# A change to a kernel

A Trainium2 kernel in raw Bass. Each change is traced through the code before it is run; then its result is given, and at the end why.

## The inputs

From the reference program:

~~~python
D_MODEL = 1024
BATCH = 1
SEQ = 256
DEPTH = 2
CHUNK = 64
N_A_LAYERS = DEPTH // 2
N_B_LAYERS = DEPTH - N_A_LAYERS
GMLP_BLOCK = 128
GMLP_WIDTH = D_MODEL
GMLP_GROUPS = 8
GMLP_GROUP_DIM = GMLP_WIDTH // GMLP_GROUPS
N_HEADS = 16
HEAD_DIM = D_MODEL // N_HEADS
LEFT_CHUNKS = 8
BAND = (LEFT_CHUNKS + 1) * CHUNK
PAD = LEFT_CHUNKS * CHUNK
REL_CLIP = 128
REL_SIZE = 2 * REL_CLIP + 1
D_FF = ((8 * D_MODEL // 3 + 127) // 128) * 128
CONV_WIDTH = 3
EPS = 1e-6
NEG_INF = -1e30
PLE_DIM = 256
SB_HEADS = 8
SB_HEAD_DIM = 64
SB_WIDTH = SB_HEADS * SB_HEAD_DIM
RW_HEADS = 8
RW_HEAD_DIM = 64
RW_WIDTH = RW_HEADS * RW_HEAD_DIM
RW_DECAY_LORA = 64
RW_AAA_LORA = 64
RW_GATE_LORA = 160
RW_GN_EPS = 64e-5
RW_IN = 3 * RW_WIDTH + RW_DECAY_LORA + RW_AAA_LORA + RW_GATE_LORA
HYB_IN = 3 * SB_WIDTH + RW_IN
HYB_OUT = SB_WIDTH + RW_WIDTH
MLA_HEADS = 16
MLA_NOPE = 64
MLA_ROPE = 32
MLA_V = 64
MLA_Q_RANK = 384
MLA_KV_RANK = 256
MLA_DOWN = MLA_Q_RANK + MLA_KV_RANK + MLA_ROPE
def setup_inputs(seed=0):
    out = dict(first_inputs(seed))
    for name, value in second_inputs(seed + 1).items():
        if name != "x":
            out[name + "_2"] = value
    return out
def setup_inputs(seed=0):
    import zlib
    import numpy as np
    out = dict(_drawn_inputs(seed))
    spreads = {}
    factors = {'a_v_norm_g': 5.007,
     'a_b_s': 7.592,
     'kv_norm_g': 8.0,
     'b_norm_g': 8.0,
     'f_conv_b': 5.26,
     'ffn_conv_b_2': 8.0,
     'ple_gate_norm_2': 5.866,
     'rw_a0_2': 4.227,
     'rw_k_k_2': 2.999,
     'rw_ln_w_2': 3.168,
     'rw_ln_b_2': 8.0,
     'mla_q_norm_2': 8.0,
     'mla_kv_norm_2': 5.198}
    for name, (base, spread) in spreads.items():
        noise = np.random.default_rng([zlib.crc32(name.encode()), seed]).standard_normal(out[name].shape)
        drawn = base * np.exp(spread * noise) if base else spread * noise
        out[name] = __import__('jax').numpy.asarray(drawn.astype(out[name].dtype))
    for name, factor in factors.items():
        out[name] = (out[name] * factor).astype(out[name].dtype)
    return out
~~~

## The kernel

This version passes the check below. Parts that the changes do not touch are left out, as marked.

~~~python
from contextlib import ExitStack
import numpy as np
import concourse.bass as bass
from concourse import mybir
F32 = mybir.dt.float32
F32R = mybir.dt.float32r
I32 = mybir.dt.int32
ALU = mybir.AluOpType
ACT = mybir.ActivationFunctionType
AX_X = mybir.AxisListType.X
P = 128
T = 256
D = 1024
KD = D // P
FF = 2816
KF = FF // P
PAIRS = KF // 2
# ... lines 18 to 55 left out
EARLY_AT = {n: i for i, n in enumerate(EARLY)}
# ... lines 57 to 60 left out
FOLD_AT = {n: i for i, n in enumerate(FOLDED)}
# ... lines 62 to 91 left out
def build(nc, stream, x_t, vecs, wst, bsp, rel, hyc, w0, lora, mlc, pos, p_t, out):
    with ExitStack() as ctx:
        def sem(name):
            return ctx.enter_context(nc.semaphore(name))
        def sb(name, shape, dt=F32, where=ctx):
            return where.enter_context(nc.sbuf_tensor(name, shape, dt))
# ... lines 98 to 110 left out
        with ExitStack() as ph:
            xt = sb("xt", [P, KD, T], where=ph)
            xA = sb("xA", [P, KD, 2, T], F32R, ph)
            with ExitStack() as f:
                hid = sb("hid", [P, KF, 2, T], F32R, f)
                up_acc = [sb(f"up_acc{i}", [P, 2, T], where=f) for i in range(2)]
# ... lines 117 to 180 left out
        ps = ctx.enter_context(nc.psum_tensor("ps", [P, 8, 512], F32))
        eye, ones = eye_ones[:, 0:P], eye_ones[:, P:2 * P]
        def half(bank, h):
            return ps[:, bank, T * h:T * h + T]
# ... lines 185 to 200 left out
        lo_made = sem("lo_made")
        chunk_used = sem("chunk_used")
# ... lines 203 to 210 left out
        rs_made = sem("rs_made")
        gate_half, tail_sq = sem("gate_half"), sem("tail_sq")
        fin_sq, fin_folded, fin_made, fin_mean, fin_scaled = [
            sem(n) for n in ("fin_sq", "fin_folded", "fin_made", "fin_mean", "fin_scaled")]
        xt_made = sem("xt_made")
        x_hi_made = sem("x_hi_made")
        x_lo_made = sem("x_lo_made")
        raw_hi = sem("raw_hi")
        raw_lo = sem("raw_lo")
        raw_scaled = sem("raw_scaled")
        dve_own = sem("dve_own")
        act_own = sem("act_own")
        up_lin, gate_lin = sem("up_lin"), sem("gate_lin")
# ... lines 224 to 229 stand in the diff
        gm_evac, gm_sums, gm_std, gm_scaled, gm_mixed, gm_masked = [
            sem(n) for n in ("gm_evac", "gm_sums", "gm_std", "gm_scaled", "gm_mixed", "gm_masked")]
        qkv_evac, bias_ready = sem("qkv_evac"), sem("bias_ready")
        bias_landed = sem("bias_landed")
        scored, max_made, exp_made, prob_made, prob_turned, turned_copied, mixed = [
            sem(n) for n in ("scored", "max_made", "exp_made", "prob_made", "prob_turned", "turned_copied", "mixed")]
        o_hi, o_lo = sem("o_hi"), sem("o_lo")
        hy_landed, lora_landed = sem("hy_landed"), sem("lora_landed")
        hy_evac, hy_lin, hy_mixed = sem("hy_evac"), sem("hy_lin"), sem("hy_mixed")
        z_made, log_made, stick_made, after_made, arg_made, w_made, w_masked, sb_mixed, sb_hi, sb_lo = [
            sem(n) for n in ("z_made", "log_made", "stick_made", "after_made", "arg_made", "w_made", "w_masked",
                             "sb_mixed", "sb_hi", "sb_lo")]
# ... lines 242 to 263 left out
        def wait_mat(eng, i, n, but=None):
# ... lines 265 to 280 left out
        class Own:
            def __init__(self, eng, s):
                self.eng, self.s, self.n = eng, s, 0
            def mark(self, ins):
                ins.then_inc(self.s, 1)
                self.n += 1
                return self.n
            def wait(self, n=None):
                self.eng.wait_ge(self.s, self.n if n is None else n)
        class Chunk:
            def __init__(self, first, it=None):
                self.first, self.it, self.slot = first, it, first % RING
            def count(self, more):
                return self.first + more if self.it is None else self.it * RING + (self.first + more)
            def landed(self):
                n = 16 * (self.first // RING + 1)
                return n if self.it is None else self.it * 16 + n
            def ahead(self):
                if self.it is None and self.first + AHEAD >= NCH:
                    return None
                return Chunk(self.first + AHEAD, self.it)
# ... lines 302 to 306 left out
        def wait_up(eng, g):
            if g in ends_chunk:
                eng.wait_ge(chunk_used, ends_chunk[g] + 1)
# ... lines 310 to 312 left out
        def _(sp):
# ... lines 314 to 328 left out
            def load(c):
                sp.wait_ge(lo_made, c + 1 - RING)
# ... lines 331 to 333 left out
            for (first, last), (then, _) in zip(LOOPED, LOOPED[1:]):
                with sp.Fori(first, last) as it:
                    for s in range(RING):
                        sp.wait_ge(lo_made, it * RING + (s + 1 - RING))
                        src = stream[bass.ds(it * RING + s, 1)].rearrange("a p n -> p (a n)")
# ... lines 339 to 346 left out
        def _(pool):
            def add_squares(n):
                pool.wait_ge(sq_made, 4 * n + 2)
                nc.gpsimd.tensor_tensor(xt[:, 0:2, :], xt[:, 0:2, :], xt[:, 2:4, :], ALU.add).then_inc(sq_added, 1)
                if n in FOLDED:
                    pool.wait_ge(sq_made, 4 * n + 3)
                    pool.wait_ge(sq_added, ADDED_BY[n] + 1)
                    nc.gpsimd.tensor_tensor(xt[:, 0:2, :], xt[:, 0:2, :], xt[:, 4:6, :], ALU.add).then_inc(sq_added, 1)
# ... lines 355 to 375 left out
            pool.wait_ge(hid_lo, 3 * PAIRS)
# ... lines 377 to 386 left out
        def _(act):
            own = Own(act, act_own)
            def split_hi(c):
# ... lines 390 to 392 left out
                at_least(act, chunk_used, c.count(1 - RING))
                nc.scalar.activation(w_hi[c.slot][:], raw[c.slot][:], ACT.Copy).then_inc(hi_made, 1)
            def inverse_root(dst, sums, width, made):
                own.mark(nc.scalar.activation(dst, sums, ACT.Ln, bias=col("eps"), scale=1.0 / width))
                own.wait()
# ... lines 398 to 415 left out
            def root_norm(n):
                act.wait_ge(ss_summed, n + 1)
                inverse_root(rs[:], half(4, 0), D, rs_made)
# ... lines 419 to 433 left out
            def ffn(f, n):
                c0, base, both = C0[f"up{f}"], PAIRS * f, f < 2
                goff = KF if both else 0
                def linear(acc, bank, q, off):
                    for b in range(2):
                        j = 2 * q + b if isinstance(q, int) else q * 2 + b
                        last = nc.scalar.activation(acc[:, b, :], half(bank, b), ACT.Identity,
# ... lines 441 to 443 left out
                def gate(q, par):
                    act.wait_ge(gate_conv, q + (base + 1))
                    nc.scalar.activation(gate_acc[par][:], gate_acc[par][:],
                                         ACT.Silu if both else ACT.Gelu).then_inc(gate_on, 1)
                def round_hid(q, par):
                    act.wait_ge(prod_made, q + (base + 1))
                    nc.scalar.activation(rows(hid, q * 2, 2, 0), up_acc[par][:], ACT.Copy).then_inc(hid_hi, 1)
                def pair(q, par, cu, cg, first=False, second=False):
                    if second and f == 2:
                        gate(q - 1, 1 - par)
                        split_hi(cu.ahead())
                    elif not first:
                        split_hi(cu.ahead())
                        gate(q - 1, 1 - par)
                    if both:
                        act.wait_ge(chunk_used, cu.count(1))
                        if first:
                            act.wait_ge(raw_scaled, SCALED_AT[n] + 1)
                        if not (first or second):
                            act.wait_ge(hid_lo, q + (base - 1))
                        linear(up_acc[par], 2 * par, q, 0).then_inc(up_lin, 1)
                    gate_first = first and f == 2
                    if not gate_first:
                        split_hi(cg.ahead())
                    if not first:
                        round_hid(q - 1, 1 - par)
                    act.wait_ge(chunk_used, cg.count(1))
                    if first:
                        act.wait_ge(raw_scaled, SCALED_AT[n] + 2)
                    if not (first or second):
                        act.wait_ge(prod_made, q + (base - 1))
                    linear(gate_acc[par], 2 * par + 1, q, goff).then_inc(gate_lin, 1)
                    if gate_first:
                        split_hi(cg.ahead())
                nc.scalar.preload_act_table_set("silu_and_others" if both else "gelu_and_others")
                pair(0, 0, Chunk(c0), Chunk(c0 + 1), first=True)
                pair(1, 1, Chunk(c0 + 2), Chunk(c0 + 3), second=True)
                pair(2, 0, Chunk(c0 + 4), Chunk(c0 + 5))
                with act.Fori(0, (PAIRS - 3) // 2) as it:
                    for j in range(2):
                        pair(it * 2 + (3 + j), (3 + j) % 2, Chunk(c0 + 6 + 2 * j, it), Chunk(c0 + 7 + 2 * j, it))
# ... lines 485 to 542 left out
            own.wait()
# ... lines 544 to 547 left out
            own.wait()
            def gelu(g):
                act.wait_ge(chunk_used, g + 1)
# ... lines 551 to 587 left out
            def qkv_copy(g):
                act.wait_ge(chunk_used, C0["at_k"] + g + 1)
# ... lines 590 to 660 left out
            def log_parts(u):
# ... lines 662 to 666 left out
                own.wait()
                own.mark(nc.scalar.activation(buf, buf, ACT.Exp, scale=-1.0))
                own.wait()
# ... lines 670 to 680 left out
            def hy_copy(g):
                act.wait_ge(chunk_used, c0 + g + 1)
# ... lines 683 to 724 left out
            own.wait()
# ... lines 726 to 788 left out
            for b in range(2):
                act.wait_ge(y_var, b + 1)
                own.mark(nc.scalar.activation(slot[14][:, 2 * b:2 * b + 2, :],
                                              ps[:, b, :].rearrange("p (b t) -> p b t", b=2), ACT.Ln,
                                              bias=col("gn_eps")))
                own.wait()
# ... lines 795 to 812 left out
            def ple(i):
# ... lines 814 to 817 left out
                for b in range(4):
                    if b < 3:
                        act.wait_ge(e_done, 3 * i + b + 1)
                    else:
                        act.wait_ge(chunk_used, c0 + 1)
# ... lines 823 to 827 left out
                for g in range(4):
# ... lines 829 to 831 left out
                    elif i:
# ... lines 833 to 835 left out
                        act.wait_ge(chunk_used, c.count(1))
# ... lines 837 to 839 left out
                    act.wait_ge(chunk_used, c.count(1))
# ... lines 841 to 852 left out
            def split_nope_hi(c):
                act.wait_ge(raw_landed[c.slot], c.landed())
                act.wait_ge(chunk_used, c.count(1 - RING))
# ... lines 856 to 866 left out
            def latent_roots():
                act.wait_ge(c_ss, 2)
                own.mark(nc.scalar.activation(ml_tok[:, 0:2], ps[:, 4, 0:2], ACT.Ln, bias=col("eps"), scale=1.0 / 384))
                own.mark(nc.scalar.activation(ml_tok[:, 2:4], ps[:, 4, 2:4], ACT.Copy))
                own.wait()
# ... lines 872 to 941 left out
        def _(dve):
            own = Own(dve, dve_own)
            def link(ins):
                own.mark(ins)
                own.wait()
            def split_lo(c):
                if c is None:
                    return
                dve.wait_ge(hi_made, c.count(1))
                nc.vector.tensor_tensor(w_lo[c.slot][:], raw[c.slot][:], w_hi[c.slot][:].bitcast(F32),
                                        ALU.subtract).then_inc(lo_made, 1)
            def root(n):
                dve.wait_ge(rs_made, n + 1)
            def fold_squares(n):
                dve.wait_ge(sq_made, 4 * n + 4)
                dve.wait_ge(sq_added, ADDED_BY[n] + 2)
                nc.vector.tensor_tensor(xt[:, 6:8, :], xt[:, 6:8, :], xt[:, 0:2, :], ALU.add).then_inc(sq_folded, 1)
            def refine(y, sums, width, tmp):
                link(nc.vector.tensor_tensor(tmp, y, y, ALU.mult))
                link(nc.vector.scalar_tensor_tensor(out=tmp, in0=sums, scalar=EPS * width, in1=tmp, op0=ALU.add, op1=ALU.mult))
                link(nc.vector.tensor_scalar(tmp, tmp, -0.5 / width, 1.5, ALU.mult, ALU.add))
# ... lines 963 to 968 left out
            def rope_angles():
# ... lines 970 to 977 left out
                link(nc.vector.tensor_scalar(ml_n, ml_ang, 1.0 / two_pi, col("turn"), ALU.mult, ALU.add))
                link(nc.vector.tensor_scalar(ml_n, ml_n, magic, None, ALU.add))
                link(nc.vector.tensor_scalar(ml_n, ml_n, magic, None, ALU.subtract))
                for c in (c1, c2, c3):
                    link(nc.vector.scalar_tensor_tensor(out=ml_ang, in0=ml_n, scalar=-c, in1=ml_ang, op0=ALU.mult, op1=ALU.add))
                link(nc.vector.tensor_scalar(ml_ang, ml_ang, col("phase"), None, ALU.add))
# ... lines 984 to 1002 left out
            def scale_early(n, i, c, bank):
                dve.wait_ge(chunk_used, c + 1)
                two = ps[:, bank, :].rearrange("p (b t) -> p b t", b=2)
                nc.vector.tensor_tensor(two, two, rs[:].unsqueeze(1).broadcast_to([P, 2, T]),
                                        ALU.mult).then_inc(raw_scaled, 1)
            def add_quarter(b, bank):
                nc.vector.tensor_tensor(hT[:, 2 * b:2 * b + 2, :], hT[:, 2 * b:2 * b + 2, :],
                                        ps[:, bank, :].rearrange("p (b t) -> p b t", b=2),
                                        ALU.add).then_inc(h_updated, 1)
            def add_projection(name, n, banks=(4, 5, 6, 7)):
                for g in range(4):
                    split_lo(Chunk(C0[name] + g).ahead())
                    dve.wait_ge(chunk_used, C0[name] + g + 1)
                    add_quarter(g, banks[g])
# ... lines 1017 to 1021 left out
            def ffn(f, n):
                c0, base, both = C0[f"up{f}"], PAIRS * f, f < 2
                goff = KF if both else 0
                nblk = 2 * KF if both else KF
                taps = 4 if both else 2
                tap0 = 4 * PAIRS * min(f, 2) + 2 * PAIRS * max(f - 2, 0)
                def convolve(acc, bank, q, off, nth):
                    for b in range(2):
                        j = q * 2 + b
                        nc.vector.scalar_tensor_tensor(out=acc[:, b, 2:T], in0=half(bank, b)[:, 0:T - 2],
                                                       scalar=dcol(f"cw{f}", j, off), in1=acc[:, b, 2:T],
                                                       op0=ALU.mult, op1=ALU.add).then_inc(tap_done, 1)
                    for b in range(2):
                        j = q * 2 + b
                        dve.wait_ge(tap_done, q * taps + (tap0 + nth + b + 1))
                        last = nc.vector.scalar_tensor_tensor(out=acc[:, b, 1:T], in0=half(bank, b)[:, 0:T - 1],
# ... lines 1038 to 1044 stand in the diff
                        up = up_acc[par][:]
                    else:
                        up = ps[:, 2 * par, :].rearrange("p (b t) -> p b t", b=2)
                        if isinstance(q, int) and q == 0:
# ... lines 1049 to 1060 stand in the diff
                            scale_early(n, i, c0 + i, i)
                    elif product_first:
                        product(q - 1, 1 - par)
                        split_lo(Chunk(c0 + 1).ahead())
                        split_lo(cu.ahead())
                    else:
                        split_lo(cu.ahead())
                    if both:
# ... lines 1069 to 1075 stand in the diff
                    convolve(gate_acc[par], 2 * par + 1, q, goff, taps - 2).then_inc(gate_conv, 1)
                    if not first:
                        rest_hid(q - 1, 1 - par)
# ... lines 1079 to 1087 stand in the diff
                with dve.Fori(0, 2) as it:
                    for s in range(RING):
                        split_lo(Chunk(d0 + s, it).ahead())
                if f == 2:
                    rope_angles()
                if f >= 2:
                    dve.wait_ge(p_hi, f - 1)
                    nc.vector.tensor_tensor(pl_x[:, :, 1, :], pl_in[:], pl_x[:, :, 0, :].bitcast(F32),
                                            ALU.subtract).then_inc(p_lo, 1)
                for s in range(8, PAIRS - 1):
                    split_lo(Chunk(d0 + s).ahead())
                for b in range(4):
                    if b < 3:
                        dve.wait_ge(down_bank, 3 * f + b + 1)
                    else:
                        dve.wait_ge(chunk_used, d0 + PAIRS)
# ... lines 1104 to 1110 left out
                if n + 1 == N_HY:
                    for b in (0, 4):
                        dve.wait_ge(sq_made, 4 * N_HY + b // 2 + 2)
                        own.mark(nc.vector.tensor_tensor(xt[:, b + 2:b + 4, :], xt[:, b + 2:b + 4, :], xt[:, b:b + 2, :],
                                                         ALU.add))
                    own.wait()
                    nc.vector.tensor_tensor(xt[:, 6:8, :], xt[:, 6:8, :], xt[:, 2:4, :], ALU.add).then_inc(sq_folded, 1)
                    dve.wait_ge(fin_sq, 4)
                    for i in (2, 3):
                        own.mark(nc.vector.tensor_tensor(slot[i][:, 0:2, :], slot[i][:, 0:2, :], slot[i][:, 2:4, :], ALU.add))
                    own.wait()
                    nc.vector.tensor_tensor(slot[2][:, 0:2, :], slot[2][:, 0:2, :], slot[3][:, 0:2, :],
                                            ALU.add).then_inc(fin_folded, 1)
                split_lo(Chunk(d0 + PAIRS - 1).ahead())
                if n + 1 == N_AT:
                    split_lo(Chunk(C0["at_k"]).ahead())
            def biased_max(a, m, bias, sign, by=None):
# ... lines 1128 to 1131 left out
                for i in range(2):
                    for t, (lo, hi) in enumerate(((0, P), (P, 384))):
                        n = 4 * m + 2 * i + t
                        last = nc.vector.tensor_tensor_reduce(pr[:, i, lo:hi], ps[:, 4 + i, lo:hi], bias(i, t), sign, 3e38,
                                                              ALU.add, ALU.min, st[:, 0, n:n + 1])
# ... lines 1137 to 1143 left out
            def normalise(a, m):
# ... lines 1145 to 1147 left out
                for i in range(2):
                    for t, (lo, hi) in enumerate(((0, P), (P, 384))):
# ... lines 1150 to 1164 left out
            nc.vector.tensor_tensor(w_lo[0][:, KD * P:CHUNK], raw[0][:, KD * P:CHUNK], w_hi[0][:, KD * P:CHUNK].bitcast(F32),
                                    ALU.subtract).then_inc(lo_made, 1)
# ... lines 1167 to 1172 left out
            nc.vector.tensor_tensor(w_lo[1][:, KD * P:CHUNK], raw[1][:, KD * P:CHUNK], w_hi[1][:, KD * P:CHUNK].bitcast(F32),
                                    ALU.subtract).then_inc(lo_made, 1)
# ... lines 1175 to 1183 left out
            def v_sums(g):
                dve.wait_ge(gm_evac, g + 3)
                for t in range(2):
                    own.mark(nc.vector.tensor_tensor_reduce(
                        gm_junk[:], vnat[:, t, T * g:T * g + T], vnat[:, t, T * g:T * g + T], 1.0, 0.0, ALU.mult,
                        ALU.add, gm_sum[:, 4 * t + g:4 * t + g + 1]))
                    own.wait()
# ... lines 1191 to 1194 left out
            nc.vector.tensor_reduce(gm_rs[:, 2:4], gm_sum[:].rearrange("p (t g) -> p t g", t=2), AX_X,
                                    ALU.add).then_inc(gm_sums, 1)
# ... lines 1197 to 1199 left out
            for k in range(KD):
# ... lines 1201 to 1209 left out
                link(nc.vector.scalar_tensor_tensor(
                    out=xk, in0=half(4 + k // 2, k % 2).rearrange("p (n i) -> p n i", n=2), scalar=col("a_vnorm", k),
                    in1=bsb[:, k:k + 1, :].broadcast_to([P, 2, P]), op0=ALU.mult, op1=ALU.add))
# ... lines 1213 to 1281 left out
            nc.vector.tensor_scalar(om_mu[:], col("rw_mu", 0, 15), -1.0, 1.0, ALU.mult, ALU.add).then_inc(mu_ready, 1)
# ... lines 1283 to 1298 left out
            def add_after(u):
                dve.wait_ge(after_made, u + 1)
                nc.vector.tensor_tensor(sb_ls[u % 2][:], sb_ls[u % 2][:],
                                        ps[:, 4 + 2 * (u % 2):6 + 2 * (u % 2), 0:384], ALU.add).then_inc(arg_made, 1)
# ... lines 1303 to 1309 left out
            def shift(g):
                dve.wait_ge(hy_lin, g + 1)
                for b in range(2 if g < 7 else 1):
                    dst = mixed_block(2 * g + b)
                    last = nc.vector.scalar_tensor_tensor(out=dst[:, 1:T], in0=half(hy_bank(g), b)[:, 0:T - 1],
                                                          scalar=col("rw_mu", 2 * g + b), in1=dst[:, 1:T],
                                                          op0=ALU.mult, op1=ALU.add)
# ... lines 1317 to 1332 left out
            for t in range(2):
                dve.wait_ge(w_proj, t + 1)
                nc.vector.tensor_tensor(flat(3)[:, 512 * t:512 * t + 512], ps[:, 2 + t, :], w0b, ALU.add).then_inc(w_arg, 1)
# ... lines 1336 to 1349 left out
            own.wait()
# ... lines 1351 to 1401 left out
            def with_eye(i, dst, factor):
                for b in range(2):
                    dve.wait_ge(mat_done, 2 * MADE_AT.get(i, i) + b + 1)
                    nc.vector.scalar_tensor_tensor(out=part(dst, b), in0=halves(i, b), scalar=float(factor),
                                                   in1=wide(eye64), op0=ALU.mult, op1=ALU.add).then_inc(mat_dve, 1)
# ... lines 1407 to 1418 left out
            for b in range(2):
                nc.vector.scalar_tensor_tensor(out=part(11, b), in0=part(10, b), scalar=-1.0, in1=wide(eye64),
                                               op0=ALU.mult, op1=ALU.add).then_inc(imdt_made, 1)
# ... lines 1422 to 1435 left out
            for c in range(NRCH):
# ... lines 1437 to 1442 left out
                if 1 <= c < 3:
                    dve.wait_ge(g_out, c)
                    for k in (2 * c - 2, 2 * c - 1):
                        nc.vector.scalar_tensor_tensor(out=slot[9][:, k, :], in0=slot[9][:, k, :], scalar=col("rw_lnb", k),
                                                       in1=slot[4][:, k, :], op0=ALU.add, op1=ALU.mult).then_inc(bonus_made, 1)
# ... lines 1448 to 1453 left out
                else:
                    link(nc.vector.tensor_tensor(states[c % 2], states[(c - 1) % 2], small(2), ALU.add))
# ... lines 1456 to 1461 left out
            for k in range(RBLK):
                own.mark(nc.vector.scalar_tensor_tensor(out=slot[15][:, k, :], in0=slot[12][:, k, :],
# ... lines 1464 to 1466 left out
            for b in range(2):
                own.wait()
# ... lines 1469 to 1471 left out
                nc.vector.tensor_tensor(y, y, slot[9][:, 2 * b:2 * b + 2, :], ALU.add).then_inc(ro_made, 1)
# ... lines 1473 to 1477 left out
            for g in range(4):
                if g == 1 or g == 2:
                    split_lo(Chunk(co + g).ahead())
                dve.wait_ge(chunk_used, co + g + 1)
# ... lines 1482 to 1493 left out
            def gained(k):
                own.mark(nc.vector.tensor_scalar(pl_sq[:, k, :], hT[:, k, :], col("fin2", k), None, ALU.mult))
            def gate_tail(n):
                for b in range(2):
                    dve.wait_ge(g_on, 8 + b)
                    link(nc.vector.tensor_tensor(pl_sg[1][:, b, :], pl_sg[1][:, b, :], pl_e[:, 6 + b, :], ALU.mult))
                    link(nc.vector.tensor_tensor(hT[:, 6 + b, :], hT[:, 6 + b, :], pl_sg[1][:, b, :], ALU.add))
                    nc.vector.tensor_tensor(xt[:, 6 + b, :], hT[:, 6 + b, :], hT[:, 6 + b, :], ALU.mult).then_inc(tail_sq, 1)
                    gained(6 + b)
            def ple(i):
# ... lines 1504 to 1507 left out
                for evacs, to, by in ((2, 0, 2), (4, 4, 6), (4, 4, 0)):
                    dve.wait_ge(e_evac, 4 * i + evacs)
                    if by == 0:
                        own.wait()
                    added = nc.vector.tensor_tensor(pl_sq[:, to:to + 2, :], pl_sq[:, to:to + 2, :],
                                                    pl_sq[:, by:by + 2, :], ALU.add)
                    if by:
                        own.mark(added)
# ... lines 1516 to 1518 left out
                for k in range(KD):
                    own.mark(nc.vector.scalar_tensor_tensor(out=pl_e[:, k, :], in0=half(k // 2, k % 2),
                                                            scalar=col(f"pl_norm{i}", k), in1=pl_rb[:], op0=ALU.mult,
                                                            op1=ALU.mult))
                own.wait()
                for g in range(4):
# ... lines 1525 to 1532 left out
                    nc.vector.tensor_tensor(hT[:, 2 * g:2 * g + 2, :], hT[:, 2 * g:2 * g + 2, :], pl_sg[g % 2][:],
                                            ALU.add).then_inc(h_updated, 1)
# ... lines 1535 to 1549 left out
            def split_nope_lo(c):
                dve.wait_ge(hi_made, c.count(1))
                nc.vector.tensor_tensor(packed(w_lo[c.slot]), nope(raw[c.slot]), packed(w_hi[c.slot]).bitcast(F32),
                                        ALU.subtract).then_inc(lo_made, 1)
# ... lines 1554 to 1558 left out
            def query_root():
# ... lines 1560 to 1562 left out
                link(nc.vector.scalar_tensor_tensor(out=tmp, in0=ps[:, 4, 0:2], scalar=EPS * 384, in1=tmp, op0=ALU.add,
                                                    op1=ALU.mult))
                link(nc.vector.tensor_scalar(tmp, tmp, 0.5 / 384, -1.5, ALU.mult, ALU.add))
# ... lines 1566 to 1644 left out
            own.wait()
# ... lines 1646 to 1650 left out
        def _(pe):
            def three(out, wh, wl, xh, xl, start, stop):
                nc.tensor.matmul(out, wh, xh, start=start, stop=False, skip_group_check=True)
                nc.tensor.matmul(out, wh, xl, start=False, stop=False, skip_group_check=True)
                return nc.tensor.matmul(out, wl, xh, start=False, stop=stop, skip_group_check=True)
            def three_natural(out, xh, xl, wh, wl, start, stop):
                nc.tensor.matmul(out, xh, wh, start=start, stop=False, skip_group_check=True)
                nc.tensor.matmul(out, xh, wl, start=False, stop=False, skip_group_check=True)
                return nc.tensor.matmul(out, xl, wh, start=False, stop=stop, skip_group_check=True)
            def plain(out, lhsT, rhs, start=True, stop=True):
                return nc.tensor.matmul(out, lhsT, rhs, start=start, stop=stop, skip_group_check=True)
            def weight(c, i, n=1):
                return w_hi[c.slot][:, P * i:P * (i + n)], w_lo[c.slot][:, P * i:P * (i + n)]
            def keep_clock(n, bank=6):
                for _ in range(n):
                    plain(ps[:, bank, 0:P], ones, ones)
# ... lines 1667 to 1690 left out
            def wide_chunk(c, bank, x, ready=None, between={}, blocks=2):
                if c not in in_halves:
                    pe.wait_ge(lo_made, c.count(1))
                for k in range(KD):
                    if k in between:
                        between[k]()
                    if ready is not None:
                        ready(k, x_hi_made)
                        for part in range(2):
                            for b in range(blocks):
                                plain(half(bank, b), weight(c, 2 * k + b)[part], x[:, k, 0, :],
                                      k == 0 and b == 0 and part == 0, False)
                        ready(k, x_lo_made)
                        for b in range(blocks):
                            last = plain(half(bank, b), weight(c, 2 * k + b)[0], x[:, k, 1, :], False, k == KD - 1)
                        continue
                    for b in range(blocks):
# ... lines 1708 to 1713 stand in the diff
                    if k in between:
                        between[k]()
                    if ready is not None:
                        ready(k, x_lo_made)
                    for t in range(2):
                        last = three_natural(half(bank, t), x[:, k, 0, P * t:P * t + P], x[:, k, 1, P * t:P * t + P],
                                             *weight(c, 2 * k, 2), k == 0 and t == 0, k == KD - 1)
                last.then_inc(chunk_used, 1)
            def x_ready(o):
                def ready(k, made):
                    for u, (lo, _) in enumerate(UNITS):
                        if lo == k:
                            pe.wait_ge(made, 5 * o + u + 1)
                return ready
            def early_ready(n):
                def ready(k, made):
                    if k % 2 == 0:
                        pe.wait_ge(raw_hi if made is x_hi_made else raw_lo, 4 * EARLY_AT[n] + k // 2 + 1)
                return ready
            def early_pair(n, ca, cb, at):
                x, ready = early_tile(n), early_ready(n)
                pe.wait_ge(lo_made, cb.count(1))
                for k in range(KD):
                    if k == at:
                        sum_folded(n)
                    ready(k, x_hi_made)
                    for bank, c in enumerate((ca, cb)):
                        for part in range(2):
                            for b in range(2):
                                plain(half(bank, b), weight(c, 2 * k + b)[part], x[:, k, 0, :],
                                      k == 0 and b == 0 and part == 0, False)
                    ready(k, x_lo_made)
                    for bank, c in enumerate((ca, cb)):
                        for b in range(2):
                            last = plain(half(bank, b), weight(c, 2 * k + b)[0], x[:, k, 1, :], False, k == KD - 1)
                        if k == KD - 1:
                            last.then_inc(chunk_used, 1)
# ... lines 1751 to 1760 stand in the diff
                def down(d, c, start=False, stop=False):
                    pe.wait_ge(lo_made, c.count(1))
                    pe.wait_ge(hid_lo, d + (base + 1))
                    for b in range(KD):
                        for k in range(2):
                            if isinstance(d, int):
                                xh, xl = hid[:, 2 * d + k, 0, :], hid[:, 2 * d + k, 1, :]
                            else:
                                xh, xl = [rows(hid, d * 2 + k, 1, i).rearrange("p a t -> p (a t)") for i in range(2)]
                            last = three(half(4 + b // 2, b % 2), *weight(c, KD * k + b), xh, xl,
                                         start and k == 0 and b % 2 == 0, stop and k == 1)
                        if stop and b % 2 and b < KD - 1:
                            last.then_inc(down_bank, 1)
# ... lines 1774 to 1783 stand in the diff
                    for s in range(RING):
                        down(it * RING + (1 + s), Chunk(d0 + 1 + s, it))
                down(9, Chunk(d0 + 9))
                down(10, Chunk(d0 + 10), stop=True)
            def project(name, x, ready):
                for g in range(4):
                    wide_chunk(Chunk(C0[name] + g), 4 + g, x, ready if g == 0 else None)
            pe.wait_ge(cleared, 1)
            for _ in range(12):
                plain(ps[:, 6, 0:P], wsT[:, 0, :], wsT[:, 0, :])
            pe.wait_ge(first_lo, 1)
            wide_chunk(in_halves[0], 0, xA, early_ready(N_GM), {4: lambda: pe.wait_ge(lo_made, 1)})
            pe.wait_ge(second_lo, 1)
            wide_chunk(in_halves[1], 1, xA, None, {4: lambda: pe.wait_ge(lo_made, 2)})
# ... lines 1798 to 1819 left out
            wide_chunk(Chunk(6), 2, xA)
            pe.wait_ge(gm_evac, 4)
            wide_chunk(Chunk(7), 3, xA, None, {2: spatial_mix})
# ... lines 1823 to 1825 left out
            def scores(m):
# ... lines 1827 to 1830 left out
                for i, r in enumerate(rows2):
                    plain(ps[:, 4 + i, 0:P], at_qT[r, m, 0:P], at_k[r, m, 0:P])
                for i, r in enumerate(rows2):
# ... lines 1834 to 1859 left out
            wide_chunk(Chunk(c0 + 2), 2, early_tile(N_AT))
            wide_chunk(Chunk(c0 + 3), 3, xB, x_ready(OUT_KV))
            pe.wait_ge(qkv_evac, 1)
            wide_chunk(Chunk(c0 + 4), 0, xA, x_ready(OUT_Q))
            pe.wait_ge(qkv_evac, 2)
            wide_chunk(Chunk(c0 + 5), 1, xA, None, {2: lambda: scores(0), 6: lambda: scores(1)})
            pe.wait_ge(qkv_evac, 5)
            wide_chunk(Chunk(c0 + 6), 0, xA, None, {4: lambda: turn(0, 0), 5: lambda: scores(2)})
            pe.wait_ge(qkv_evac, 6)
            wide_chunk(Chunk(c0 + 7), 1, xA, None, {2: lambda: turn(0, 1), 3: lambda: scores(3), 6: lambda: turn(0, 2)})
# ... lines 1870 to 1880 left out
            wide_chunk(Chunk(C0["at_o"]), 4, xA, ready_o, {2: lambda: mixes(6, 7)})
            for g in range(1, 4):
                wide_chunk(Chunk(C0["at_o"] + g), 4 + g, xA)
            ffn(1, N_FF1, OUT_FF1, xA)
            def stick_scores(u):
# ... lines 1886 to 1892 left out
                for i in range(2):
                    bank = 4 + 2 * (u % 2) + i
                    r = slice(64 * i, 64 * i + 64)
                    plain(ps[:, bank, 0:T], sb_k[r, u, 0:P], sb_q[r, u, :])
                    last = plain(ps[:, bank, T:384], sb_k[r, u, P:T], sb_q[r, u, P:T])
                last.then_inc(z_made, 1)
            def stick_after(u):
                pe.wait_ge(log_made, u + 1)
                for i in range(2):
                    bank = 4 + 2 * (u % 2) + i
                    plain(ps[:, bank, 0:384], h_after, sb_l[u % 2][:, i, :], stop=False)
                    last = plain(ps[:, bank, P:T], ones, sb_l[u % 2][:, i, T:384], start=False)
# ... lines 1905 to 1916 left out
            def head_sums(bank, src, mat_, signal, ready):
                for b in range(RBLK):
                    ready(b)
                    last = plain(half(bank + b // 2, b % 2), mat_, slot[src][:, b, :])
# ... lines 1921 to 1926 left out
            for g in range(14):
# ... lines 1928 to 1937 left out
                elif g < EARLY[N_HY][1]:
                    wide_chunk(Chunk(c0 + g), hy_bank(g), early_tile(N_HY))
                elif g >= 12:
                    natural_chunk(Chunk(c0 + g), hy_bank(g), xA, None, stick_in[g])
                else:
                    wide_chunk(Chunk(c0 + g), hy_bank(g), xA, x_ready(OUT_HY) if g == EARLY[N_HY][1] else None,
# ... lines 1944 to 1969 left out
            def product(i, lhs, rhs, needs, used=None):
                for b in range(2):
                    if i == 0 and b:
                        pe.wait_ge(hy_evac, 6)
                    for j, n in needs:
                        wait_mat(pe, j, n * (b + 1))
                    if i >= BESIDE + 4:
                        wait_mat(pe, i - 4, EVACS.get(i - 4, 1) * (b + 1))
                    elif i < BESIDE and 2 * i + b >= 3:
                        j, h = divmod(2 * i + b - 3, 2)
                        wait_mat(pe, j, EVACS.get(j, 1) * (h + 1))
                    for p in (2 * b, 2 * b + 1):
                        for c in range(NRCH):
                            at = ((p % 2) * NRCH + c) * RCH
                            for hf in range(2):
                                out = ps[64 * hf:64 * hf + 64, product_bank(i, b), at:at + RCH]
                                right = eye[64 * hf:64 * hf + 64, 64 * hf:64 * hf + 64] if rhs is None else tile(rhs, hf, p, c)
                                last = plain(out, tile(lhs, hf, p, c), right)
                    last.then_inc(mat_done, 1)
            pe.wait_ge(factors, 5)
            pe.wait_ge(hy_evac, 5)
            product(0, 4, None, ())
            stick_after(2)
            product(1, 1, None, ())
            stick_after(3)
            product(2, 2, None, ())
            stick_mix(2)
            product(3, 8, 4, ())
            product(4, 4, 8, ())
            stick_mix(3)
            product(5, 1, 8, ())
            product(6, 4, 0, ())
            product(7, 1, 0, ())
            wait_mat(pe, 4, 4)
            product(8, 10, 7, ((3, 1), (4, 2)))
            product(9, 7, 10, ((3, 1), (4, 2)))
# ... lines 2006 to 2008 left out
            product(11, 2, 11, ((8, 1),))
            product(10, 4, 1, ((8, 1), (9, 1)))
            product(13, 10, 7, ((10, 1), (11, 1)))
            product(12, 7, 10, ((10, 1), (11, 1)))
            product(14, 15, 2, ((13, 1),))
            product(15, 2, 15, ((13, 1),))
            product(16, 10, 4, ((14, 1), (15, 1)))
            product(17, 4, 10, ((14, 1), (15, 1)))
            product(18, 2, 11, ((16, 1), (17, 1)))
            product(19, 7, 1, ((14, 1), (12, 1)))
            product(20, 15, 10, ((16, 1), (19, 1)))
# ... lines 2020 to 2026 left out
            def out_rows(g, k):
                for b in range(2):
                    last = three(half(4 + g, b), *weight(co[g], 2 * k + b), xB[:, k, 0, :], xB[:, k, 1, :],
# ... lines 2030 to 2051 left out
            for c in range(NRCH):
# ... lines 2053 to 2057 left out
                elif c:
                    if c == 2:
                        pe.wait_ge(lo_made, co[3].count(1))
# ... lines 2061 to 2095 left out
            for g in range(4):
# ... lines 2097 to 2100 left out
                last.then_inc(chunk_used, 1)
            ffn(2, N_FF2, OUT_FF2)
            def last_gate(n, c):
                pe.wait_ge(lo_made, c.count(1))
                pe.wait_ge(h_updated, 4 * n + 1)
                for b, out in enumerate((half(5, 0), half(1, 0))):
# ... lines 2107 to 2110 left out
                    last.then_inc(chunk_used if b else gate_half, 1)
            def ple(i):
# ... lines 2113 to 2115 left out
                pe.wait_ge(lo_made, c.count(1))
# ... lines 2117 to 2124 left out
                last.then_inc(chunk_used, 1)
# ... lines 2126 to 2153 left out
            for m in range(KD):
                c = Chunk(C0["ml_k"] + m // 4)
                if m % 4 == 0:
                    pe.wait_ge(lo_made, c.count(1))
# ... lines 2158 to 2173 left out
                last.then_inc(chunk_used if m % 4 == 3 else up_done, 1)
            c = Chunk(C0["ml_v"])
            pe.wait_ge(lo_made, c.count(1))
            for i in range(4):
# ... lines 2178 to 2182 left out
                last.then_inc(chunk_used if i == 3 else up_done, 1)
            def q_pair(m):
# ... lines 2185 to 2191 left out
                for i in range(6 * m, 6 * m + 6):
                    (h, k), c = divmod(i, 3), Chunk(C0["ml_q"] + i // 16)
                    if i % 16 == 0:
                        pe.wait_ge(lo_made, c.count(1))
                    last = three(half(m % 2, h % 2), *weight(c, i % 16), xA[:, k, 0, :], xA[:, k, 1, :],
                                 k == 0 and h % 2 == 0, k == 2)
                    if i % 16 == 15:
                        last.then_inc(chunk_used, 1)
# ... lines 2200 to 2247 left out
            pe.wait_ge(lo_made, Chunk(C0["ml_o"]).count(1))
# ... lines 2249 to 2254 left out
            pe.wait_ge(lo_made, Chunk(C0["ml_o"] + 1).count(1))
# ... lines 2256 to 2268 left out
            for k in (6, 7):
                for g in range(2):
                    last = o_rows(g, (k,))
                    if k == 7:
                        last.then_inc(chunk_used, 1)
# ... lines 2274 to 2289 left out
def _paired(w):
    up, gate = _by_columns(w[:, :FF]), _by_columns(w[:, FF:])
# ... lines 2292 to 2299 left out
    after = (i[:, None] > i[None, :])
# ... lines 2301 to 2392 left out
~~~

## The check

Each version is built for the chip and then run in the instruction-level simulator with its race detector on. The run must end, and the outputs must be finite and agree with the reference within bounds. A version can fail by a data race, a semaphore race, a deadlock, NaN or inf, wrong values, a read of memory that it has not written, or a refusal by the build. The simulator fills memory that was never written with NaN and refuses most reads of bytes that still belong to an earlier tile.

## Change 1, to the kernel above

~~~diff
--- before.py
+++ after.py
@@ -224,6 +224,7 @@
         tap_done = sem("tap_done")
         up_conv, gate_conv = sem("up_conv"), sem("gate_conv")
         gate_on = sem("gate_on")
+        up_summed = sem("up_summed")
         prod_made = sem("prod_made")
         hid_hi, hid_lo = sem("hid_hi"), sem("hid_lo")
         down_bank = sem("down_bank")
@@ -1038,7 +1039,7 @@
                                                               scalar=dcol(f"cw{f}", j, off + nblk),
                                                               in1=acc[:, b, 1:T], op0=ALU.mult, op1=ALU.add)
                     return last
-                def product(q, par):
+                def product(q, par, split=False):
                     dve.wait_ge(gate_on, q + (base + 1))
                     if both:
                         dve.wait_ge(up_conv, q + (base + 1))
@@ -1049,12 +1050,19 @@
                             dve.wait_ge(raw_scaled, SCALED_AT[n] + 1)
                         if not isinstance(q, int) or q >= 2:
                             dve.wait_ge(hid_lo, q + (base - 1))
+                        if split:
+                            for b, bank in enumerate((2 * par, 4 + par)):
+                                nc.vector.tensor_reduce(up_acc[par][:, b, :],
+                                                        ps[:, bank, :].rearrange("p (i t) -> p t i", i=2),
+                                                        AX_X, ALU.add).then_inc(up_summed, 1)
+                            dve.wait_ge(up_summed, q * 2 + (14 * (f - 2) - 2))
+                            up = up_acc[par][:]
                     nc.vector.tensor_tensor(up_acc[par][:], up, gate_acc[par][:], ALU.mult).then_inc(prod_made, 1)
                 def rest_hid(q, par):
                     dve.wait_ge(hid_hi, q + (base + 1))
                     nc.vector.tensor_tensor(rows(hid, q * 2, 2, 1), up_acc[par][:], rows(hid, q * 2, 2, 0).bitcast(F32),
                                             ALU.subtract).then_inc(hid_lo, 1)
-                def pair(q, par, cu, cg, first=False, second=False):
+                def pair(q, par, cu, cg, first=False, second=False, split=False):
                     product_first = second and f == 2
                     if first:
                         for i in range(2):
@@ -1069,7 +1077,7 @@
                         dve.wait_ge(up_lin, q + (base + 1))
                         convolve(up_acc[par], 2 * par, q, 0, 0).then_inc(up_conv, 1)
                     if not (first or product_first):
-                        product(q - 1, 1 - par)
+                        product(q - 1, 1 - par, split)
                     if not (first and f == 2):
                         split_lo(cg.ahead())
                     dve.wait_ge(gate_lin, q + (base + 1))
@@ -1079,9 +1087,13 @@
                 pair(0, 0, Chunk(c0), Chunk(c0 + 1), first=True)
                 pair(1, 1, Chunk(c0 + 2), Chunk(c0 + 3), second=True)
                 pair(2, 0, Chunk(c0 + 4), Chunk(c0 + 5))
-                with dve.Fori(0, (PAIRS - 3) // 2) as it:
+                with dve.Fori(0, (PAIRS - 3) // 2 - (not both)) as it:
                     for j in range(2):
-                        pair(it * 2 + (3 + j), (3 + j) % 2, Chunk(c0 + 6 + 2 * j, it), Chunk(c0 + 7 + 2 * j, it))
+                        pair(it * 2 + (3 + j), (3 + j) % 2, Chunk(c0 + 6 + 2 * j, it), Chunk(c0 + 7 + 2 * j, it),
+                             split=not both)
+                if not both:
+                    pair(9, 1, Chunk(c0 + 18), Chunk(c0 + 19), split=True)
+                    pair(10, 0, Chunk(c0 + 20), Chunk(c0 + 21))
                 product(PAIRS - 1, (PAIRS - 1) % 2)
                 rest_hid(PAIRS - 1, (PAIRS - 1) % 2)
                 d0 = C0[f"dn{f}"]
@@ -1708,6 +1720,14 @@
                         last = three(half(bank, b), *weight(c, 2 * k + b), x[:, k, 0, :], x[:, k, 1, :],
                                      k == 0 and b == 0, k == KD - 1)
                 last.then_inc(chunk_used, 1)
+            def split_chunk(c, banks, x):
+                pe.wait_ge(lo_made, c.count(1))
+                for k in range(KD):
+                    for b, bank in enumerate(banks):
+                        wh, wl = weight(c, 2 * k + b)
+                        plain(ps[:, bank, :], wh, x[:, k].rearrange("p i t -> p (i t)"), k == 0, False)
+                        last = plain(half(bank, 0), wl, x[:, k, 0, :], False, k == KD - 1)
+                last.then_inc(chunk_used, 1)
             def natural_chunk(c, bank, x, ready=None, between={}):
                 pe.wait_ge(lo_made, c.count(1))
                 for k in range(KD):
@@ -1751,10 +1771,13 @@
             def ffn(f, n, o, x=xB):
                 c0, base, both = C0[f"up{f}"], PAIRS * f, f < 2
                 up_used = up_conv if both else prod_made
-                def pair(q, par, cu, cg, ready=None):
+                def pair(q, par, cu, cg, ready=None, split=False):
                     if ready is None:
                         pe.wait_ge(up_used, q + (base - 1))
-                    wide_chunk(cu, 2 * par, x, ready)
+                    if split:
+                        split_chunk(cu, (2 * par, 4 + par), x)
+                    else:
+                        wide_chunk(cu, 2 * par, x, ready)
                     if ready is None:
                         pe.wait_ge(gate_conv, q + (base - 1))
                     wide_chunk(cg, 2 * par + 1, x)
@@ -1774,10 +1797,16 @@
                     last.then_inc(chunk_used, 1)
                 early_pair(n, Chunk(c0), Chunk(c0 + 1), 4)
                 pair(1, 1, Chunk(c0 + 2), Chunk(c0 + 3), x_ready(o))
-                pair(2, 0, Chunk(c0 + 4), Chunk(c0 + 5))
-                with pe.Fori(0, (PAIRS - 3) // 2) as it:
+                if not both:
+                    pe.wait_ge(rs_made, n + 1)
+                pair(2, 0, Chunk(c0 + 4), Chunk(c0 + 5), split=not both)
+                with pe.Fori(0, (PAIRS - 3) // 2 - (not both)) as it:
                     for j in range(2):
-                        pair(it * 2 + (3 + j), (3 + j) % 2, Chunk(c0 + 6 + 2 * j, it), Chunk(c0 + 7 + 2 * j, it))
+                        pair(it * 2 + (3 + j), (3 + j) % 2, Chunk(c0 + 6 + 2 * j, it), Chunk(c0 + 7 + 2 * j, it),
+                             split=not both)
+                if not both:
+                    pair(9, 1, Chunk(c0 + 18), Chunk(c0 + 19))
+                    pair(10, 0, Chunk(c0 + 20), Chunk(c0 + 21))
                 d0 = C0[f"dn{f}"]
                 down(0, Chunk(d0), start=True)
                 with pe.Fori(0, 2) as it:
~~~

### Trace

1. Hunks in order.
 - Semaphore `up_summed` is added.
 - DVE `product` gains `split`: two `tensor_reduce` per product, from banks `2*par` and `4+par` into `up_acc[par]`, counted on `up_summed`.
 - DVE `pair` passes `split` to `product(q - 1, ...)`. Its loop is one trip shorter for f>=2, with pairs 9 and 10 unrolled.
 - PE `split_chunk` is added: 512-column matmuls into two banks.
 - PE `pair` gains `split`. A `rs_made` wait is added before pair 2, the loop is shortened, and pairs 9 and 10 are unrolled.

2. Which pairs are split on each engine? PAIRS = 22//2 = 11, and `(PAIRS - 3) // 2 - (not both)` is 3 for f>=2 and 4 otherwise.
 - PE: q=0 by `early_pair`, q=1 wide, q=2 split. Loop trips 0, 1, 2 give q=3,4 / 5,6 / 7,8, all split. q=9 and q=10 are wide. Split set: 2..8.
 - DVE: `pair(2)` runs product(1) unsplit. Loop pairs 3..8 run product(2)..product(7) split. `pair(9, ..., split=True)` runs product(8) split. `pair(10)` runs product(9) unsplit, and the trailing product(10) is unsplit. Split set: 2..8.
 The sets agree. For f<2 nothing is split.

3. Do the chunks still line up? Trip 2 ends with q=8, whose chunks by two per pair are c0+16 and c0+17. The unrolled pairs name c0+18/19 and c0+20/21. `Chunk.count` with `it` gives it*RING+first+more. Each trip takes four chunks, and the old fourth trip covered the same four indices, so a plain `first` gives the same counts once RING is 4 (the step the old loop relied on). Slots are `first % RING`, and c0+18 is 12 past c0+6, the same slot. ACT and SP loops are unchanged and see the same `lo_made` and `chunk_used` totals: `split_chunk` increments `chunk_used` once, on its last matmul. Parities 9→1 and 10→0 match (3+j)%2.

4. Is `split_chunk` the same arithmetic? `wide_chunk` uses `three`: wh·xh + wh·xl + wl·xh into `half(bank, b)`. Now, per block b, `plain(ps[:, bank, :], wh, x[:, k]...)` puts wh·xh in columns 0..255 and wh·xl in 256..511, then wl·xh is added to `half(bank, 0)`. The sum of the two halves is the old value. The input is xB for f=2 (`x=xB` by default); the indexing `x[:, k, 0, :]`, `x[:, k, 1, :]` shows [P, KD, 2, T], so `x[:, k]` is [P, 2, 256] and flattens to 512 contiguous columns. The Trainium skill's TensorE page allows 512 moving columns, and 512 fp32 fill one bank exactly.

5. Do the start flags harm a group? Blocks b=0 and b=1 are in different banks, and each bank's first matmul at k==0 has start true over all 512 columns. By the PSUM page this clears the bank's bits and overwrites. The wl matmul has start False and adds onto set bits. At k=1..7 both add. Columns 256..511 never see a stop. Is that refused on read? `stick_after` does the same: its 0:384 matmul has `stop=False` and only P:T gets a later stop, and the PSUM page says the last flag has no effect on hardware. All matmuls skip the group check. Closed.

6. Is the reduce legal? `ps[:, bank, :].rearrange("p (i t) -> p t i", i=2)` is [P, 256, 2], AX_X reduces the last dim, and the output `up_acc[par][:, b, :]` is [P, 256] fp32 SBUF. It has one PSUM input, on VectorE. Bank `2*par` holds b=0 and `4+par` holds b=1, matching `(2 * par, 4 + par)` on PE with the same par, since DVE passes 1-par for q-1.

7. Counts on `up_summed`: 7 split products × 2 = 14 per f. The wait is 2q + 14(f-2) - 2. f=2: q=2 → 2, q=5 → 8, q=8 → 14. f=3: q=2 → 16, q=8 → 28. Each equals the total after that product's two increments, so no partial count passes and none is unreachable. Only DVE increments it, and each product waits before the next. The multiply reads `up_acc` after this wait, so the same-engine read-after-write is covered. It writes in place element by element, as `up` and the output are the same view.

8. May the reduce overwrite `up_acc[par]`? The last earlier readers are ACT `round_hid(q-2)` and DVE `rest_hid(q-2)`. `dve.wait_ge(hid_lo, q + (base - 1))` stands before the split block. For q=2 it is base+1, that is `rest_hid(0)` finished, which itself waited `hid_hi`. Middle q=5: base+4, `rest_hid(3)`. q=8: base+7, `rest_hid(6)`. Covered.

9. Is the bank complete when reduced? product(q) waits `gate_on` q+base+1. That follows `gate_conv`, then `gate_lin`, then `chunk_used` of cg, which PE issues after cu. The Trainium skill's TensorE page says matmuls complete in program order, so banks `2*par` and `4+par` are finished. PE may meanwhile be in pair q+1, with banks 2(1-par), 3-2par and 5-par, all disjoint from those. Pair q+2 waits `prod_made` >= q+2+base-1 = base+q+1, product(q) done. No collision.

10. Who else holds bank 4 before q=2? `root_norm` reads `half(4, 0)` on ACT. The new `pe.wait_ge(rs_made, n + 1)` comes after that read: Ln is marked and `own.wait()` follows before the rest of `inverse_root`. Deadlock? The next wait, `prod_made` base+1, already needs product(0), which needs `scale_early` and hence `rs`. Nothing new is required.

11. Bank 5 before q=3, and bank 4's projection output? For a preceding projection, `add_quarter` reads banks 4..7 on DVE into hT. PE pair 1 waits `x_ready(o)` for all units of the updated input, after those reads. The MLA output banks are in left-out lines, but any hT update precedes that wait too.

12. End of the region: `down(0, start=True)` writes banks 4..7 and itself waits only `hid_lo` base+1. Could product(8) still be reducing bank 4, or product(7) bank 5? PE pair(10) first waits `prod_made` 10+base-1 = base+9, which product(8) supplies after both reduces. PE is in order, so `down(0)` comes after. The unsplit products 9 and 10 read only banks 2 and 0. Closed.

13. Integer branches with q=9 and 10: in product(9), `q >= 2` is true and it waits `hid_lo` base+8, as the loop did. `convolve` and `rest_hid` take plain ints as pair 2 does. `keep_clock` defaults to bank 6. One more semaphore is added; the total is in left-out lines, and growth is one.

14. Nothing stays open on printed lines. The riskiest new access is `down(0)` overwriting bank 4 after product(8)'s reduce, closed by `pe.wait_ge(up_used, q + (base - 1))` in pair(10). Next is PE's first write of bank 4, closed by the `rs_made` wait. The remaining doubt lies in unseen users of banks 4 and 5. The forecast is a pass.

Verdict before the run: it passes the check (chance of passing: 88 in 100).

### Result

The version passed the check. It also gave the right result on a Trainium2 chip.

## Why change 1 passed

A near version failed with a data race:

~~~text
RaceCondition: Single-core race (core 0)
READ(up_acc0) without proper synchronization with prior op WRITE(up_acc0) which is DVE instruction #840, but this READ is only synchronized with DVE instructions through #837.
Prior Instruction I-3973 : DVE TensorReduce wait:S[hid_lo]>=R[DVE_tmp_3970] out=[dt.float32@up_acc0_set:[[512, 128], [1, 256]]] in=[dt.float32@ps_set:[[4096, 128], [1, 256], [256, 2]]] op=AluOpType.add axis=AxisListType.X  update:S[dve_own]++1
[cut]
~~~

From that version to this one:

~~~diff
--- before.py
+++ after.py
@@ -225,4 +225,5 @@
         up_conv, gate_conv = sem("up_conv"), sem("gate_conv")
         gate_on = sem("gate_on")
+        up_summed = sem("up_summed")
         prod_made = sem("prod_made")
         hid_hi, hid_lo = sem("hid_hi"), sem("hid_lo")
@@ -1052,8 +1053,8 @@
                         if split:
                             for b, bank in enumerate((2 * par, 4 + par)):
-                                own.mark(nc.vector.tensor_reduce(up_acc[par][:, b, :],
-                                                                 ps[:, bank, :].rearrange("p (i t) -> p t i", i=2),
-                                                                 AX_X, ALU.add))
-                            own.wait()
+                                nc.vector.tensor_reduce(up_acc[par][:, b, :],
+                                                        ps[:, bank, :].rearrange("p (i t) -> p t i", i=2),
+                                                        AX_X, ALU.add).then_inc(up_summed, 1)
+                            dve.wait_ge(up_summed, q * 2 + (14 * (f - 2) - 2))
                             up = up_acc[par][:]
                     nc.vector.tensor_tensor(up_acc[par][:], up, gate_acc[par][:], ALU.mult).then_inc(prod_made, 1)
~~~

The fragile place is the read-after-write inside `product`: two `tensor_reduce` write `up_acc[par]`, and the multiply on the same engine reads it at once. The Trainium skill's VectorE page says the DRAIN does not make that safe; a semaphore does.

The near version used `own.mark` and `own.wait()`. `Own` counts in Python (`self.n += 1`), while the `Fori` body is traced once for three trips. Each trip has two split products, so four marks are counted but twelve increments happen. From the second trip the fixed wait values are already met, so the wait holds nothing back. After the loop `own` is eight short, so product(8)'s wait is met early too.

The message fits: the prior write is a TensorReduce into `up_acc0` with `S[dve_own]++1`, and the READ is synchronized only through #837, not #840. The reading instruction is cut; it is likely the multiply. Which trip failed is not shown.

Here `dve.wait_ge(up_summed, q * 2 + (14 * (f - 2) - 2))` follows the loop's q. For f=2 it gives 2, 8 and 14 at q = 2, 5 and 8, each the exact total after that product's two increments. For f=3 it runs from 16 to 28. The rule comes from the skill page and the message; the miscount comes from the code.

The trace in hindsight. The forecast was right. Step 7 decided it: 7 split products times 2 is 14 per `f`, and each wait equals the total so far in every trip. It did not say that a Python-side counter such as `own` would fail in the loop. One detail is wrong: step 12 says that `down` itself waits only on `hid_lo`, but it also waits on `lo_made`; the conclusion stands. Step 11, on earlier users of banks 4 and 5, and step 13's semaphore total rested on left-out lines; step 10 leaned on the left-out rest of `inverse_root`. The pass settles these for the simulator and the build, and the chip run gave the right result. The 512-column matmuls and the columns without a stop flag in steps 4 and 5 are settled too.

To carry over. When a same-engine write and read are added inside a `Fori` body, check that the wait value grows with the loop variable by the increments of each trip. A counter kept in Python, like `Own.n`, advances only once for the traced body.
